# A change to a kernel

A Trainium2 kernel in raw Bass. Each change is traced through the code before it is run; then its result is given, and at the end why.

## The inputs

From the reference program:

~~~python
D_MODEL = 1024
BATCH = 1
SEQ = 512
DEPTH = 1
CHUNK = 64
N_META = 16
LN_EPS = 1e-5
RMS_EPS = 1e-6
HG_HEADS = 8
HG_DK = 128
HG_DV = D_MODEL // HG_HEADS
HG_K_WIDTH = HG_HEADS * HG_DK
HG_V_WIDTH = HG_HEADS * HG_DV
LRU_WIDTH = D_MODEL
LRU_BLOCKS = 8
LRU_BLOCK = LRU_WIDTH // LRU_BLOCKS
CONV_W = 4
LRU_C = 8.0
SPLIT_SIZES = (HG_K_WIDTH, HG_K_WIDTH, HG_V_WIDTH, HG_V_WIDTH, LRU_WIDTH, LRU_WIDTH, D_MODEL, D_MODEL)
IN_COLS = 2 * HG_K_WIDTH + 2 * HG_V_WIDTH + 2 * LRU_WIDTH + 2 * D_MODEL
N_EXPERTS = 64
TOP_K = 6
D_EXPERT = 256
D_SHARED = 256
ROUTED_SCALE = 2.5
EXPERT_BLOCK = 128
DEEPNORM_ALPHA = (2.0 * DEPTH) ** 0.25
DEEPNORM_BETA = (8.0 * DEPTH) ** -0.25
kernel_name = 'hybrid_hgrn2_rglru_moe_block'
~~~

The reference program's inputs, by name, type and shape:

~~~text
x: float32 [1, 512, 1024]
meta_tokens: float32 [16, 1024]
ln_in_g: float32 [1024]
ln_in_b: float32 [1024]
w_in: float32 [1, 1024, 8192]
b_in: float32 [1, 8192]
hg_lb_logits: float32 [2, 1024]
hg_norm_g: float32 [1, 128]
conv_w: float32 [1, 4, 1024]
conv_b: float32 [1, 1024]
lru_wa: float32 [1, 8, 128, 128]
lru_ba: float32 [1, 1024]
lru_wx: float32 [1, 8, 128, 128]
lru_bx: float32 [1, 1024]
lru_lambda: float32 [1, 1024]
w_out: float32 [1, 1024, 1024]
ln1_g: float32 [1, 1024]
ln1_b: float32 [1, 1024]
router_w: float32 [1, 1024, 64]
router_bias: float32 [1, 64]
we_gate: float32 [1, 64, 1024, 256]
we_up: float32 [1, 64, 1024, 256]
we_down: float32 [1, 64, 256, 1024]
ws_gate: float32 [1, 1024, 256]
ws_up: float32 [1, 1024, 256]
ws_down: float32 [1, 256, 1024]
ln2_g: float32 [1, 1024]
ln2_b: float32 [1, 1024]
~~~

## The kernel

This version passes the check below. Parts that the changes do not touch are left out, as marked.

~~~python
from contextlib import ExitStack
import numpy as np
import concourse.bass as bass
from concourse import mybir
P = 128
D = 1024
KB = D // P
META = 16
T = 512
TA = META + T
TT = T // P
HEADS = 8
GROUPS = 8
GQ, GF, GV, GO, GX, GL, GHG, GLRU = range(8)
PAIRS = GROUPS // 2
PARTS = 4
W_ORDER = (GF, GV, GQ, GX, GO, GL, GHG, GLRU)
EARLY = 2
CHUNK = 64
# ... lines 20 to 30 left out
CHUNK_W = 2048
CHUNKS = 3
PAIR = 2
# ... lines 34 to 39 left out
MERGED_CHUNK, NORM_CHUNK = 4, 9
# ... lines 41 to 43 left out
LN_EPS, RMS_EPS = 1e-5, 1e-6
# ... lines 45 to 56 left out
class Steps:
    def __init__(self, eng, sem, base=0):
        self.eng, self.sem, self.base, self.n = eng, sem, base, 0
    def __call__(self, ins):
        self.n += 1
        ins.then_inc(self.sem, 1)
        self.eng.wait_ge(self.sem, self.base + self.n)
    def add(self, ins):
        self.n += 1
        ins.then_inc(self.sem, 1)
    def sync(self):
        self.eng.wait_ge(self.sem, self.base + self.n)
def program(nc, a, out, stop=9, dbg=None):
    with ExitStack() as whole:
        sems = {}
        def sem(name):
            if name not in sems:
                sems[name] = whole.enter_context(nc.semaphore(name))
            return sems[name]
        top = [(nc.sbuf_base + 63) // 64 * 64]
        def sb(name, shape, dt=F32, at=None):
            size = int(np.prod(shape[1:])) * (2 if dt == BF16 else 4)
            if at is None:
                at = top[0]
                top[0] += (size + 63) // 64 * 64
                assert top[0] <= nc.sbuf_usable_end, (name, top[0])
            return nc.alloc_sbuf_tensor_at(name, shape, dt, offset=at)
        pair = [whole.enter_context(nc.psum_tensor(f"pair{i}", [P, 1024], F32)) for i in range(4)]
        banks = [pair[i // 2][:, (i % 2) * 512:(i % 2) * 512 + 512] for i in range(8)]
        mem = {}
        mem["ident"] = sb("ident", [P, P])
        mem["ones"] = sb("ones", [P, P])
        mem["acc"] = sb("acc", [P, TT, D])
        raw_at = top[0]
# ... lines 91 to 99 left out
        mem["h1_rows"] = nc.dram_tensor("h1_rows", (T, D), F32, kind="Internal").ap()
        mem["w_raw"] = sb("w_raw", [P, PAIRS, 2, D])
        after_w = top[0]
        front(nc, a, sem, sb, banks, mem, stop, dbg, top, raw_at, ring_end, phase, after_w)
        if stop <= 2:
            return
        top[0] = phase
        pairs = Pairs(sem, sb, banks, mem, top)
        out_and_route(nc, a, sem, sb, banks, pair, mem, stop, dbg, top, raw_at, pairs)
# ... lines 109 to 111 left out
        if stop <= 4:
            dump(nc, sem, dbg, mem["acc"][:, :, :])
            return
        top[0] = phase
        output_norm(nc, a, sem, sb, mem, out)
def project_out(pe, mem, banks, t, n, j):
    return pe.matmul(banks[2 * (t % 2) + n][:, :], mem["merged"][:, j, t * P:(t + 1) * P],
                     mem["w_raw"][:, j // 2, j % 2, n * 512:(n + 1) * 512], start=(j == 0), stop=(j == HEADS - 1))
def front(nc, a, sem, sb, banks, mem, stop, dbg, top, raw_at, ring_end, phase, after_w):
    ident, ones, acc, merged, w_raw = (mem[n] for n in ("ident", "ones", "acc", "merged", "w_raw"))
    low, low_end = [raw_at], raw_at + MERGED_CHUNK * CHUNK_W * 4
    def sb_low(name, shape):
        at = low[0]
        low[0] += int(np.prod(shape[1:])) * 4
        assert low[0] <= low_end
        return sb(name, shape, at=at)
    top[0] = raw_at + (MERGED_CHUNK + 2) * CHUNK_W * 4
    hT = [sb(f"hT{n}", [P, KB, TA], F32R) for n in range(2)]
    par = [sb(f"par{s}", [P, NCOL]) for s in range(2)]
    lw = [sb(f"lw{s}", [P, 2, P]) for s in range(2)]
    cols = sb("cols", [P, 2, KB])
    cmask = sb("cmask", [P, CHUNK])
    mid, mid_end = [top[0]], phase
    def sb_mid(name, shape):
        at = mid[0]
        mid[0] += (int(np.prod(shape[1:])) * 4 + 63) // 64 * 64
        assert mid[0] <= mid_end, (name, mid, mid_end)
        return sb(name, shape, at=at)
    assert top[0] <= ring_end
# ... lines 141 to 148 stand in the diff
    def load_pair(sp, j, m):
        sp.dma_start(w_raw[:, m], a["w_in"][j, :, m]).then_inc(sem(f"w_here_{m}"), 16)
    def split_hi(act, j, n):
# ... lines 152 to 263 stand in the diff
        b = sb_low("b", [P, TA])
        q = sb_low("q", [P, T])
        eq = sb_low("eq", [P, T])
# ... lines 267 to 273 stand in the diff
        vt = sb("vt", [P, TT, P])
        vm = sb_mid("vm", [META, P])
        sc = sb_low("sc", [P, TT, CHUNK])
        S = sb_low("S", [P, NCH, P])
        vT = sb("vT", [P, TA])
        o2 = vT[:, 0:T]
        rms = sb("rms", [P, T])
        y = sb("y", [P, T])
        xr = sb_mid("xr", [P, CONV_W - 1 + TA])
        xc = sb_mid("xc", [P, TA])
        rr = sb_mid("rr", [P, TA])
        ii = sb_mid("ii", [P, TA])
        la = sb_mid("la", [P, TA])
        pp = sb_mid("pp", [P, TA])
        u = sb_mid("u", [P, TA])
# ... lines 289 to 295 stand in the diff
        split_at = (slice(0, TA // 2), slice(TA // 2, TA))
        wide = {GF: (BF_, BQ_), GV: (BV_, BX_), GX: (BX_, BF_)}
        halves = lambda t: t[:, :].rearrange("p (t h s) -> p t h s", t=TT, h=2)
        of_half = lambda bank: bank[:, 0:TT * CHUNK].rearrange("p (t s) -> p t s", t=TT)
        chunked = lambda t: t.rearrange("p (c s) -> p c s", c=NCH)
# ... lines 301 to 309 stand in the diff
                        sp.wait_ge(sem("w_lo_ready"), GROUPS * (j - 1) + 6 + 2 * m)
                        sp.wait_ge(sem("all_cols_here"), 16)
                    load_pair(sp, j, m)
                    if m == 0 and params:
                        load_params(sp, j, s)
            load_head(1, 1)
            with sp.Fori(1, HEADS // 2) as r:
# ... lines 317 to 324 stand in the diff
                for s in range(2):
                    j = 2 * r + s
                    def project(g, bank=None):
                        n = W_ORDER.index(g)
                        to = [(wide[g][i][:, 0:TA // 2], split_at[i]) for i in range(2)] if bank is None else \
# ... lines 330 to 335 stand in the diff
                                                     start=(k == 0 and m == 0), stop=(k == KB - 1 and m == 2))
                        return last
                    pe.wait_ge(sem("hg_taken"), j + 1)
                    pe.wait_ge(sem("l_taken"), j + 1)
                    project(GF).then_inc(pe_sem["f_done"], 1)
                    pe.wait_ge(sem("o_taken"), j + 1)
                    pe.wait_ge(sem("lru_taken"), j + 1)
                    project(GV).then_inc(pe_sem["v_done"], 1)
                    pe.wait_ge(sem("f_taken"), j + 1)
                    project(GQ, BQ_).then_inc(pe_sem["q_done"], 1)
                    pe.wait_ge(sem("v_taken"), j + 1)
                    pe.wait_ge(sem("ri_taken"), j + 1)
                    for t in range(TT):
                        pe.transpose(BV_[:, t * P:(t + 1) * P], vT[:, META + t * P:META + (t + 1) * P], ident[:])
                    pe.transpose(B7[0:META, 128:256], vT[:, 0:META], ident[:]).then_inc(pe_sem["vt_done"], 1)
                    project(GX).then_inc(pe_sem["x_done"], 1)
                    pe.wait_ge(sem("vt_taken"), j + 1)
                    project(GO, BV_).then_inc(pe_sem["o_done"], 1)
                    pe.wait_ge(sem("q_taken"), j + 1)
                    project(GL, BQ_).then_inc(pe_sem["l_done"], 1)
# ... lines 356 to 358 left out
                    pe.transpose(B7[0:META, 256:384], k_st[:, 0:META], ident[:]).then_inc(pe_sem["kt_done"], 1)
# ... lines 360 to 366 left out
                    last.then_inc(pe_sem["ri_done"], 1)
# ... lines 368 to 375 left out
                    last.then_inc(pe_sem["sc_done"], 1)
# ... lines 377 to 382 left out
                    last.then_inc(pe_sem["kv_done"], 1)
                    pe.wait_ge(sem("x_taken"), j + 1)
                    project(GHG, BF_).then_inc(pe_sem["hg_done"], 1)
# ... lines 386 to 395 left out
                    last.then_inc(pe_sem["out_done"], 1)
                    project(GLRU, BX_).then_inc(pe_sem["lru_done"], 1)
                    pe.wait_ge(sem("o2_ready"), j + 1)
                    pe.matmul(B5[:, 0:T], ones[:], o2, start=True, stop=True).then_inc(pe_sem["rms_done"], 1)
            for name in ("o_taken", "l_taken", "hg_taken", "lru_taken"):
                pe.wait_ge(sem(name), HEADS + 1)
            for j in range(HEADS):
                if j % 2 == 0:
                    pe.wait_ge(sem(f"w_here_{j // 2}"), 16 * (HEADS + 1))
                if j == HEADS - 1:
                    pe.wait_ge(sem("merged_done"), HEADS)
                for t in range(EARLY):
                    for n in range(2):
                        last = project_out(pe, mem, banks, t, n, j)
# ... lines 410 to 419 stand in the diff
                    c = lambda n: par[s][:, n:n + 1]
                    act.wait_ge(sem(f"par_here_{s}"), 16 * r + 16)
                    act.wait_ge(pe_sem["f_done"], j + 1)
                    for of, bank in zip(split_at, wide[GF]):
                        last = act.activation(sig_f[:, of], bank[:, 0:TA // 2], ACT.Sigmoid, bias=c(C_BF))
                    last.then_inc(sem("f_taken"), 1)
                    split_hi(act, j, 4)
                    act.wait_ge(sem("f_ready"), j + 1)
                    act.activation(u[:], f[:], ACT.Ln).then_inc(sem("lf_ready"), 1)
                    act.wait_ge(pe_sem["v_done"], j + 1)
                    for of, bank in zip(split_at, wide[GV]):
                        last = act.activation(vT[:, of], bank[:, 0:TA // 2], ACT.Identity, bias=c(C_BV))
                    last.then_inc(sem("v_taken"), 1)
                    split_hi(act, j, 5)
                    act.wait_ge(pe_sem["q_done"], j + 1)
                    act.activation(q[:], BQ_[:, 0:T], ACT.Silu, bias=c(C_BQ)).then_inc(sem("q_taken"), 1)
                    split_hi(act, j, 6)
                    act.wait_ge(pe_sem["vt_done"], j + 1)
                    act.activation(vm[:], B7[0:META, 128:256], ACT.Copy)
                    act.activation(vt[:].rearrange("p t c -> p (t c)"), BV_[:, 0:T], ACT.Copy).then_inc(sem("vt_taken"), 1)
# ... lines 440 to 448 left out
                    act.wait_ge(pe_sem["x_done"], j + 1)
# ... lines 450 to 453 left out
                    act.wait_ge(pe_sem["o_done"], j + 1)
                    act.activation(sg[0][:], BV_[:, 0:T], ACT.Silu, bias=c(C_BG)).then_inc(sem("o_taken"), 1)
                    split_hi(act, j + 1, 0)
                    act.wait_ge(pe_sem["l_done"], j + 1)
                    act.activation(gx[:], BQ_[:, 0:T], ACT.Identity, bias=c(C_BL)).then_inc(sem("l_taken"), 1)
                    act.wait_ge(pe_sem["kt_done"], j + 1)
                    act.activation(kTm[:], B7[0:META, 256:384], ACT.Copy)
                    act.activation(kT[:].rearrange("p t c -> p (t c)"), B4[:, 0:T], ACT.Copy).then_inc(sem("kt_taken"), 1)
                    split_hi(act, j + 1, 1)
                    act.wait_ge(pe_sem["ri_done"], j + 1)
                    act.activation(rr[:, 0:META], B7[:, 32:48], ACT.Sigmoid, bias=c(C_BA))
                    act.activation(rr[:, META:TA], B5[:, 0:T], ACT.Sigmoid, bias=c(C_BA))
                    act.activation(ii[:, 0:META], B7[:, 48:64], ACT.Sigmoid, bias=c(C_BI))
                    act.activation(ii[:, META:TA], B6[:, 0:T], ACT.Sigmoid, bias=c(C_BI)).then_inc(sem("ri_taken"), 1)
                    act.wait_ge(sem("ri_taken"), j + 2)
                    act.wait_ge(sem("gelu_arg"), j + 1)
                    act.activation(gt[:], gt[:], ACT.Sigmoid, scale=GELU_B).then_inc(sem("gelu_sig"), 1)
                    act.activation(la[:], rr[:], ACT.Exp, scale=own[s][:, 2:3])
                    act.activation(pp[:], rr[:], ACT.Tanh, scale=own[s][:, 3:4]).then_inc(sem("a_ready"), 1)
                    act.wait_ge(pe_sem["hg_done"], j + 1)
                    act.activation(sg[1][:], BF_[:, 0:T], ACT.Sigmoid, bias=c(C_BHG)).then_inc(sem("hg_taken"), 1)
                    split_hi(act, j + 1, 2)
                    act.wait_ge(pe_sem["out_done"], j + 1)
                    act.activation(halves(o2)[:, :, 0], of_half(B4), ACT.Square)
                    act.activation(halves(o2)[:, :, 1], of_half(B6), ACT.Square).then_inc(sem("o2_ready"), 1)
                    act.wait_ge(pe_sem["lru_done"], j + 1)
                    act.activation(sg[2][:], BX_[:, 0:T], ACT.Sigmoid, bias=c(C_BLRU)).then_inc(sem("lru_taken"), 1)
                    split_hi(act, j + 1, 3)
                    act.wait_ge(sem("u2_ready"), j + 1)
                    act.activation(pp[:], pp[:], ACT.Sqrt, scale=2.0).then_inc(sem("u_root"), 1)
                    act.wait_ge(pe_sem["rms_done"], j + 1)
                    act.activation(rms[:], B5[:, 0:T], ACT.Sqrt, bias=eps[:], scale=1.0 / P).then_inc(sem("rms_ready"), 1)
        @block.vector
# ... lines 487 to 492 stand in the diff
            v.wait_ge(sem("all_cols_here"), 16)
            st0(v.tensor_scalar(lam[:, 5], all_cols[:, 0], -1.0, None, ALU.mult))
            st0.add(v.tensor_scalar(lam[:, 2], lam[:, 5], 0.0, None, ALU.max))
# ... lines 496 to 501 stand in the diff
            st0(v.tensor_scalar(t_, e_, 2.0, None, ALU.add))
            st0(v.reciprocal(t_, t_))
            st0(v.tensor_tensor(t_, t_, e_, ALU.mult))
            st0(v.tensor_tensor(s2, t_, t_, ALU.mult))
            st0(v.tensor_scalar(ac, s2, 2.0 / 15, 2.0 / 13, ALU.mult, ALU.add))
            for n in (11, 9, 7, 5, 3, 1):
                st0(v.tensor_tensor(ac, ac, s2, ALU.mult))
                st0(v.tensor_scalar(ac, ac, 2.0 / n, None, ALU.add))
            st0(v.tensor_tensor(ac, ac, t_, ALU.mult))
# ... lines 511 to 519 stand in the diff
                    st = Steps(v, sem("dve2_step"), N * j + st0.n)
                    c = lambda n: par[s][:, n:n + 1]
                    v.wait_ge(sem(f"par_here_{s}"), 16 * r + 16)
                    st(v.tensor_copy(own[s][:], derived[:, bass.ds(j, 1)].rearrange("p a n -> p (a n)")))
                    v.wait_ge(sem("f_taken"), j + 1)
                    st(v.tensor_scalar(f[:], sig_f[:], own[s][:, 1:2], own[s][:, 0:1], ALU.mult, ALU.add))
                    v.tensor_scalar(kk[:], f[:], -1.0, 1.0, ALU.mult, ALU.add).then_inc(sem("f_ready"), 1)
                    v.wait_ge(sem("lf_ready"), j + 1)
                    st(v.tensor_tensor_scan(b[:], reset[:], u[:], 0.0, ALU.mult, ALU.add))
                    b4 = b[:, META:TA].rearrange("p (c i s) -> p c i s", c=NCH, i=NSUB)
                    mid = b4[:, :, :, SUB // 2 - 1:SUB // 2]
                    bc = chunked(b[:, META:TA])
                    st.add(v.tensor_tensor(chunked(k_st[:, META:TA]), bc[:, :, CHUNK - 1:CHUNK].broadcast_to([P, NCH, CHUNK]),
                                           bc, ALU.subtract))
                    v.tensor_tensor(k_st[:, 0:META], b[:, META - 1:META].broadcast_to([P, META]), b[:, 0:META],
                                    ALU.subtract).then_inc(sem("kst_arg"), 1)
                    for i in range(NSUB):
                        n = SUB * (i + 1)
                        st.add(v.tensor_tensor(k_in[:, i, :, 0:n], mid[:, :, i].broadcast_to([P, NCH, n]),
                                               bc[:, :, 0:n], ALU.subtract))
                    v.tensor_tensor(eq[:].rearrange("p (c i s) -> p (c i) s", c=NCH, i=NSUB),
                                    b4.rearrange("p c i s -> p (c i) s"),
                                    mid.rearrange("p c i s -> p (c i) s").broadcast_to([P, NCH * NSUB, SUB]),
                                    ALU.subtract).then_inc(sem("args_ready"), 1)
# ... lines 544 to 569 left out
                    v.wait_ge(pe_sem["sc_done"], j + 1)
# ... lines 571 to 573 left out
                    v.wait_ge(pe_sem["kv_done"], j + 1)
# ... lines 575 to 586 left out
                    st(v.reciprocal(u[:], u[:]))
# ... lines 588 to 593 left out
                    st(v.tensor_tensor(gx[:], gx[:], pp[:, META:TA], ALU.mult))
                    v.wait_ge(sem("lru_taken"), j + 2)
                    st(v.tensor_tensor(gx[:], gx[:], sg[2][:], ALU.mult))
                    v.wait_ge(sem("rms_ready"), j + 1)
                    st(v.reciprocal(y[:], rms[:]))
                    for h, bank in enumerate((B4, B6)):
                        st(v.scalar_tensor_tensor(halves(y)[:, :, h], of_half(bank), c(C_NG), halves(y)[:, :, h],
                                                  ALU.mult, ALU.mult))
                    v.wait_ge(sem("o_taken"), j + 2)
# ... lines 603 to 619 stand in the diff
                for n in range(PARTS):
                    split_lo(pool, j + 1, n)
    if stop <= 2:
        dump(nc, sem, dbg, merged[:, :, :])
def load_chunk(sp, a, sem, to, name, expert, c):
    src = a["w_gate_up"][expert, :, c] if c < 2 else a["w_down"][expert]
# ... lines 626 to 628 left out
def raw_here(u, c):
    return f"raw_here_{u // PAIR}_{c}"
class Pairs:
    def __init__(self, sem, sb, banks, mem, top):
        self.sem, self.mem = sem, mem
        both = range(PAIR)
        self.half = [slice(SLOTS * s, SLOTS * s + SLOTS) for s in both]
        self.Sb = [sb(f"Sb{b}", [P, TT, PAIR, SLOTS], BF16) for b in both]
        self.idx_f = [sb(f"idx_f{b}", [P, 1]) for b in both]
        self.idx = [sb(f"idx{b}", [P, 1], I32) for b in both]
        self.w_next = [sb(f"w_next{b}", [P, 1]) for b in both]
# ... lines 640 to 656 left out
    def build(self, v, b, item):
        at = self.mem["slot_of"][:, bass.ds(item, PAIR)].rearrange("p u t -> p t u")\
            .rearrange("p t (u s) -> p t u s", s=1)
        row = self.mem["iota"][:].rearrange("p (t u s) -> p t u s", t=1, u=1)
        v.tensor_tensor(self.Sb[b][:], row.broadcast_to([P, TT, PAIR, SLOTS]),
                        at.broadcast_to([P, TT, PAIR, SLOTS]), ALU.is_equal).then_inc(self.sem("S_built"), 1)
# ... lines 663 to 669 left out
        sem, GU, half = self.sem, self.GU, self.half
# ... lines 671 to 678 left out
    def gather(self, pool, p, b):
        pool.wait_ge(self.sem("idx_ready"), p + 1)
        pool.sem_inc(self.sem("gather_begun"), 1)
# ... lines 682 to 697 left out
def out_and_route(nc, a, sem, sb, banks, pair, mem, stop, dbg, top, raw_at, pairs):
    ident, ones, acc, merged, raw = (mem[n] for n in ("ident", "ones", "acc", "merged", "raw"))
# ... lines 700 to 702 left out
    low = [place]
    def sb_first(name, shape):
        at = low[0]
        low[0] += (int(np.prod(shape[1:])) * 4 + 63) // 64 * 64
        assert low[0] <= top[0], name
        return sb(name, shape, at=at)
# ... lines 709 to 714 left out
    before = sb_first("before", [P, P])
# ... lines 716 to 721 left out
    stats = sb_first("stats1", [P, TT, 2, 6])
    mv = sb_first("mv1", [P, TT, 2])
    rs = sb_first("rs1", [P, TT, 2])
    late = [raw_at + NORM_CHUNK * CHUNK_W * 4]
    def sb_late(name, shape):
        at = late[0]
        late[0] += (int(np.prod(shape[1:])) * 4 + 63) // 64 * 64
        assert late[0] <= raw_at + RING * CHUNK_W * 4, name
        return sb(name, shape, at=at)
# ... lines 731 to 740 left out
    norm = sb_late("norm", [P, TT, 2])
# ... lines 742 to 753 left out
    with nc.Block() as block:
        R, PO, W_, SM = banks[0], banks[1], banks[6], banks[7]
        @block.sync
        def _(sp):
            sp.dma_start(g1[:], a["norm_rows"][2:3].broadcast_to([P, D])).then_inc(sem("ln1_here"), 16)
            sp.dma_start(b1[:], a["norm_rows"][3:4].broadcast_to([P, D])).then_inc(sem("ln1_here"), 16)
            for t, n in ((rw, "router_w"), (rbias, "router_bias"), (before, "before"), (before2, "before2"),
                         (steps64, "steps64"), (steps4, "steps4"), (e_col, "e_col"), (iota, "iota"),
                         (onehot, "onehot"), (tok, "tok")):
                src = a[n].broadcast_to([P, E]) if n == "router_bias" else a[n]
                sp.dma_start(t[:], src).then_inc(sem("route_here"), 16)
            sp.dma_start(ws_gu[:], a["ws_gate_up"]).then_inc(sem("shared_here"), 16)
            sp.dma_start(ws_dn[:], a["ws_down"]).then_inc(sem("shared_here"), 16)
            sp.dma_start(pairs.tok_row[:], a["tok_row"]).then_inc(sem("tok_row_here"), 16)
            def ring(slot):
                load_chunk(sp, a, sem, raw[:, slot], raw_here(slot // CHUNKS, slot % CHUNKS), PAIR + slot // CHUNKS,
                           slot % CHUNKS)
            def first_pair(s, c):
                load_chunk(sp, a, sem, first[:, PAIR * c + s], f"first_here_{c}", s, c)
            for slot in range(NORM_CHUNK):
                if slot not in (MERGED_CHUNK, MERGED_CHUNK + 1):
                    ring(slot)
            for t in range(TT):
                sp.wait_ge(sem("h1_ready"), t + 1)
                sp.dma_start(h1_rows[t * P:(t + 1) * P], acc[:, t]).then_inc(sem("h1_stored"), 16)
            sp.wait_ge(sem("mix_done"), TT)
            for slot in (MERGED_CHUNK, MERGED_CHUNK + 1, NORM_CHUNK):
                ring(slot)
            sp.wait_ge(sem("shared_up_done"), 4)
            for c in range(2):
                for s in range(PAIR):
                    first_pair(s, c)
            sp.wait_ge(sem("tables_read"), 1)
            first_pair(1, 2)
            sp.wait_ge(sem("shared_done"), TT)
            first_pair(0, 2)
            for slot in range(NORM_CHUNK + 1, RING):
                ring(slot)
        @block.tensor
        def _(pe):
# ... lines 794 to 886 left out
        def _(act):
            def root(t):
                act.wait_ge(sem("var1_ready"), t + 1)
                act.activation(rs[:, t, 1:2], rs[:, t, 0:1], ACT.Sqrt).then_inc(sem("std1_ready"), 1)
            def take(t):
                act.wait_ge(sem("h1T_done"), t + 1)
                act.activation(h1T[:, :, t * P:(t + 1) * P], pair[2 + t % 2][:, :].rearrange("p (k c) -> p k c", k=KB),
                               ACT.Copy).then_inc(sem("h1T_taken"), 1)
            for t in range(EARLY):
                root(t)
            root(2)
            take(0)
            take(1)
            root(3)
            take(2)
            take(3)
            act.wait_ge(sem("logits_done"), 1)
            act.activation(sc[:].rearrange("p t e -> p (t e)"), R[:, 0:TT * E], ACT.Sigmoid).then_inc(sem("scores_ready"), 1)
            act.wait_ge(sem("shared_up_done"), 1)
            act.activation(aT[:, 0], banks[2][:, :], ACT.Silu).then_inc(sem("silu_ready"), 1)
            act.wait_ge(sem("pwT_done"), 1)
            act.activation(pwT[:].rearrange("p t c -> p (t c)"), PO[:, :], ACT.Copy).then_inc(sem("pwT_ready"), 1)
            act.wait_ge(sem("shared_up_done"), 3)
            act.activation(aT[:, 1], banks[3][:, :], ACT.Silu).then_inc(sem("silu_ready"), 1)
            pairs.take_x(act, 0, 0)
        @block.vector
        def _(v):
            st = Steps(v, sem("route_step"))
            each = lambda x, n=E: x.broadcast_to([P, TT, n])
            def mixed(t):
# ... lines 917 to 923 left out
                v.tensor_scalar(rs[:, t, 0:1], mv[:, t, 1:2], LN_EPS, None, ALU.add).then_inc(sem("var1_ready"), 1)
            def normed(t):
                v.wait_ge(sem("std1_ready"), t + 1)
                st(v.reciprocal(rs[:, t, 0:1], rs[:, t, 1:2]))
                st(v.scalar_tensor_tensor(acc[:, t], acc[:, t], mv[:, t, 0:1], g1[:], ALU.subtract, ALU.mult))
                v.scalar_tensor_tensor(acc[:, t], acc[:, t], rs[:, t, 0:1], b1[:], ALU.mult, ALU.add)\
                 .then_inc(sem("h1_ready"), 1)
# ... lines 931 to 974 left out
            def activated(j):
                v.wait_ge(sem("silu_ready"), j + 1)
                v.wait_ge(sem("shared_up_done"), 2 * j + 2)
                v.tensor_tensor(aT[:, j], aT[:, j], banks[4 + j][:, :], ALU.mult).then_inc(sem("a_shared_ready"), 1)
# ... lines 979 to 1013 left out
        def _(pool):
            pairs.gather(pool, 0, 0)
            pairs.gather(pool, 1, 1)
    if stop <= 3:
        dump(nc, sem, dbg, acc[:, :, :])
def experts(nc, a, sem, mem, pairs):
    ident, acc, raw, first = (mem[n] for n in ("ident", "acc", "raw", "first"))
    GU, XT, Y, SUM, AT = pairs.GU, pairs.XT, pairs.Y, pairs.SUM, pairs.AT
    half, both = pairs.half, range(PAIR)
# ... lines 1023 to 1026 left out
    with nc.Block() as block:
        @block.sync
        def _(sp):
            with sp.Fori(1, pairs.quads(sp)) as q:
                for h in both:
                    us = [PAIR * h + s for s in both]
                    e = [sp.value_load(mem["expert_of"][0:1, bass.ds(QUAD * q + PAIR + u, 1)], min_val=0, max_val=E - 1)
                         for u in us]
                    last = PAIR * q + h + 1 - PAIR
                    for c in range(2):
                        sp.wait_ge(sem("gu_done"), 2 * last + c + 1)
                        for u, expert in zip(us, e):
                            load_chunk(sp, a, sem, raw[:, ring_slot(u, c)], raw_here(u, c), expert, c)
                    sp.wait_ge(sem("y_done"), 2 * last + 2)
                    for u, expert in zip(us, e):
                        load_chunk(sp, a, sem, raw[:, ring_slot(u, 2)], raw_here(u, 2), expert, 2)
        @block.tensor
        def _(pe):
# ... lines 1045 to 1109 left out
        def _(act):
            def one(p, b):
                act.wait_ge(sem("gu_done"), 2 * p + 2)
                act.activation(act_s[:], GU[:, 0:F], ACT.Silu).then_inc(sem("silu2_ready"), 1)
                pairs.take_x(act, p + 1, 1 - b)
                act.wait_ge(sem("at_done"), p + 1)
                act.activation(aT[:].rearrange("p j s -> p (j s)"), AT, ACT.Copy).then_inc(sem("aT_ready"), 1)
                act.wait_ge(sem("w_ready"), p + 1)
                for m in range(2):
                    act.wait_ge(sem("y_done"), 2 * p + m + 1)
                    act.activation(y_hi[:, m * 512:(m + 1) * 512], Y[m], ACT.Copy, scale=w_now[:, 0:1])\
                       .then_inc(sem("y_hi_ready"), 1)
            one(0, 0)
            with act.Fori(0, pairs.quads(act)) as q:
                for h in both:
                    one(PAIR * q + h + 1, 1 - h)
        @block.vector
        def _(v):
# ... lines 1128 to 1140 left out
            def look_and_part(p, b):
# ... lines 1142 to 1144 left out
                for m in range(2):
                    cols = slice(m * 512, (m + 1) * 512)
                    v.wait_ge(sem("y_hi_ready"), 2 * p + m + 1)
                    v.scalar_tensor_tensor(y_lo[:, cols], Y[m], w_now[:, 0:1], y_hi[:, cols].bitcast(F32),
                                           ALU.mult, ALU.subtract).then_inc(sem("y_ready"), 1)
            v.sem_inc(sem("sum_free"), ADDS)
# ... lines 1151 to 1167 left out
        def _(pool):
            pairs.gather(pool, 2, 0)
            n_quads = pairs.quads(pool)
            with pool.Fori(0, n_quads) as q:
                for h in both:
                    pairs.gather(pool, PAIR * q + h + 3, 1 - h)
            pool.wait_ge(sem("xg_here_0"), 16 * n_quads + 32)
            pool.wait_ge(sem("xg_here_1"), 16 * n_quads + 16)
def output_norm(nc, a, sem, sb, mem, out):
    acc = mem["acc"]
    g2 = sb("g2", [P, D])
    b2 = sb("b2", [P, D])
    stats = sb("stats2", [P, TT, 2, 6])
    mv = sb("mv2", [P, TT, 2])
    rs = sb("rs2", [P, TT, 2])
    with nc.Block() as block:
        @block.sync
        def _(sp):
            sp.dma_start(g2[:], a["norm_rows"][4:5].broadcast_to([P, D])).then_inc(sem("ln2_here"), 16)
            sp.dma_start(b2[:], a["norm_rows"][5:6].broadcast_to([P, D])).then_inc(sem("ln2_here"), 16)
            for t in range(TT):
                sp.wait_ge(sem("out_ready"), t + 1)
                sp.dma_start(out[t * P:(t + 1) * P], acc[:, t]).then_inc(sem("stored"), 16)
            sp.wait_ge(sem("stored"), 16 * TT)
        @block.scalar
        def _(act):
            for t in range(TT):
                act.wait_ge(sem("var2_ready"), t + 1)
                act.activation(rs[:, t, 1:2], rs[:, t, 0:1], ACT.Sqrt).then_inc(sem("std2_ready"), 1)
        @block.vector
        def _(v):
            st = Steps(v, sem("ln2_step"))
            def stats_of(t):
                st(v.bn_stats(stats[:, t, 0], acc[:, t, 0:512]))
                st(v.bn_stats(stats[:, t, 1], acc[:, t, 512:1024]))
                st(v.bn_aggr(mv[:, t], stats[:, t]))
                v.tensor_scalar(rs[:, t, 0:1], mv[:, t, 1:2], LN_EPS, None, ALU.add).then_inc(sem("var2_ready"), 1)
            stats_of(0)
            for t in range(TT):
                if t + 1 < TT:
                    stats_of(t + 1)
                v.wait_ge(sem("std2_ready"), t + 1)
                st(v.reciprocal(rs[:, t, 0:1], rs[:, t, 1:2]))
                st(v.tensor_scalar(acc[:, t], acc[:, t], mv[:, t, 0:1], rs[:, t, 0:1], ALU.subtract, ALU.mult))
                v.wait_ge(sem("ln2_here"), 32)
                st(v.tensor_tensor(acc[:, t], acc[:, t], g2[:], ALU.mult))
                v.tensor_tensor(acc[:, t], acc[:, t], b2[:], ALU.add).then_inc(sem("out_ready"), 1)
def dump(nc, sem, dbg, ap):
    with nc.Block() as block:
        @block.sync
        def _(sp):
            sp.dma_start(dbg, ap).then_inc(sem("dumped"), 16)
            sp.wait_ge(sem("dumped"), 16)
# ... lines 1221 to 1276 left out
~~~

## The check

Each version is built for the chip and then run in the instruction-level simulator with its race detector on. The run must end, and the outputs must be finite and agree with the reference within bounds. A version can fail by a data race, a semaphore race, a deadlock, NaN or inf, wrong values, a read of memory that it has not written, or a refusal by the build. The simulator fills memory that was never written with NaN and refuses most reads of bytes that still belong to an earlier tile. The race detector takes semaphore waits and drains, with what follows from them, as order. Queue order serves between TensorE's matmuls and transposes, except in the row-tile case below; on another engine it does not order a compute instruction's write after an earlier compute instruction's read, whatever the distance. It also counts as data races, when nothing orders them, two engines on one PSUM bank and 32-partition quadrant, reads included; two matmuls from different row tiles of one tiling mode into one bank and quadrant; and two Pool instructions in which different Q7 cores both read or both write the same 16 partitions, the cores being counted from each operand's start partition. A wait on an engine's compute instruction covers its earlier compute instructions. Most reads of SBUF or PSUM bytes last written under another tensor's name are refused, padding included.

## Change 1, to the kernel above

~~~diff
--- before.py
+++ after.py
@@ -141,8 +141,6 @@
     top[0] = after_w
     w = sb("w_parts", [P, PARTS, 2, D], F32R)
     reset = sb("reset", [P, TA])
-    g_row = sb("g_row", [P, D], at=low_end + 4 * T * 4)
-    b_row = sb("b_row", [P, D], at=low_end + 6 * T * 4)
     def load_params(sp, j, s):
         sp.dma_start(par[s][:], a["head_cols"][j]).then_inc(sem(f"par_here_{s}"), 16)
         sp.dma_start(lw[s][:], a["lru_w"][j]).then_inc(sem(f"lw_here_{s}"), 16)
@@ -152,112 +150,24 @@
         act.wait_ge(sem(f"w_here_{n // 2}"), 16 * j + 16)
         act.activation(w[:, n % PARTS, 0], w_raw[:, n // 2, n % 2], ACT.Copy).then_inc(sem("w_hi_ready"), 1)
     def split_lo(pool, j, n):
-        pool.wait_ge(sem("w_hi_ready"), GROUPS * j + n + 1)
+        pool.wait_ge(sem("w_hi_ready"), GROUPS * j + n)
         pool.tensor_tensor(w[:, n % PARTS, 1], w_raw[:, n // 2, n % 2], w[:, n % PARTS, 0].bitcast(F32),
                            ALU.subtract).then_inc(sem("w_lo_ready"), 1)
-    def residual(eng, st, t):
-        st(eng.tensor_tensor(acc[:, t], acc[:, t], g_row[:], ALU.mult))
-        st(eng.tensor_tensor(acc[:, t], acc[:, t], b_row[:], ALU.add))
-    both = top[0]
-    with nc.Block() as block:
-        xin = sb("xin", [P, TT + 1, D])
-        stats = sb("stats", [P, TT + 1, 2, 6])
-        mv = sb("mv", [P, TT + 1, 2])
-        rs = sb("rs", [P, TT + 1, 2])
-        h = [sb_low(f"h{n}", [P, T]) for n in range(4)]
-        hm = sb_low("hm", [P, KB, META])
-        x_here = [sem(f"x_here{t}") for t in range(TT + 1)]
-        consts, rows_here = sem("consts_here"), sem("rows_here")
-        var_ready, std_ready, xn_ready = sem("var_ready"), sem("std_ready"), sem("xn_ready")
-        tr_ready = sem("tr_ready")
-        @block.sync
-        def _(sp):
-            for t in range(TT):
-                sp.dma_start(xin[:, t], a["x"][t * P:(t + 1) * P]).then_inc(x_here[t], 16)
-            sp.dma_start(xin[0:META, TT], a["meta"]).then_inc(x_here[TT], 16)
-            sp.dma_start(ident[:], a["ident"]).then_inc(consts, 16)
-            sp.dma_start(cols[:, 0:2], a["norm_cols"]).then_inc(consts, 16)
-            sp.dma_start(cmask[:], a["cmask"]).then_inc(consts, 16)
-            sp.dma_start(reset[:], a["reset"]).then_inc(consts, 16)
-            load_pair(sp, 0, 0)
-            load_params(sp, 0, 0)
-            for m in range(1, PAIRS):
-                load_pair(sp, 0, m)
-            sp.dma_start(g_row[:], a["norm_rows"][0:1].broadcast_to([P, D])).then_inc(rows_here, 16)
-            sp.dma_start(b_row[:], a["norm_rows"][1:2].broadcast_to([P, D])).then_inc(rows_here, 16)
-        @block.vector
-        def _(v):
-            st = Steps(v, sem("dve_step"))
-            st.add(v.memset(ones[:], 1.0))
-            for t in range(TT + 1):
-                n = P if t < TT else META
-                v.wait_ge(x_here[t], 16)
-                st.add(v.bn_stats(stats[0:n, t, 0], xin[0:n, t, 0:512]))
-                st(v.bn_stats(stats[0:n, t, 1], xin[0:n, t, 512:1024]))
-                st(v.bn_aggr(mv[0:n, t], stats[0:n, t]))
-                v.tensor_scalar(rs[0:n, t, 0:1], mv[0:n, t, 1:2], LN_EPS, None, ALU.add).then_inc(var_ready, 1)
-            for t in range(TT + 1):
-                n = P if t < TT else META
-                v.wait_ge(std_ready, t + 1)
-                st(v.reciprocal(rs[0:n, t, 0:1], rs[0:n, t, 1:2]))
-                v.tensor_scalar(acc[:, t] if t < TT else xin[0:n, t], xin[0:n, t], mv[0:n, t, 0:1], rs[0:n, t, 0:1],
-                                ALU.subtract, ALU.mult).then_inc(xn_ready, 1)
-            v.wait_ge(consts, 64)
-            for k in range(KB):
-                v.wait_ge(sem("h_ready"), k + 1)
-                st(v.tensor_copy(hT[0][:, k, META:TA], h[k % 4][:]))
-                v.tensor_tensor(hT[1][:, k, META:TA], h[k % 4][:], hT[0][:, k, META:TA].bitcast(F32), ALU.subtract)\
-                 .then_inc(sem("h_split"), 1)
-            v.wait_ge(tr_ready, KB + 1)
-            for k in range(KB):
-                st.add(v.tensor_scalar(hm[:, k], banks[4][:, k * META:(k + 1) * META], cols[:, 0, k:k + 1],
-                                       cols[:, 1, k:k + 1], ALU.mult, ALU.add))
-            st.sync()
-            st(v.tensor_copy(hT[0][:, :, 0:META], hm[:]))
-            v.tensor_tensor(hT[1][:, :, 0:META], hm[:], hT[0][:, :, 0:META].bitcast(F32), ALU.subtract)
-        @block.scalar
-        def _(act):
-            for t in range(TT + 1):
-                n = P if t < TT else META
-                act.wait_ge(var_ready, t + 1)
-                act.activation(rs[0:n, t, 1:2], rs[0:n, t, 0:1], ACT.Sqrt).then_inc(std_ready, 1)
-            act.wait_ge(consts, 64)
-            for k in range(KB):
-                act.wait_ge(tr_ready, k + 1)
-                if k >= 4:
-                    act.wait_ge(sem("h_split"), k - 3)
-                act.activation(h[k % 4][:], banks[k % 4][:, 0:T], ACT.Identity, scale=cols[:, 0, k:k + 1],
-                               bias=cols[:, 1, k:k + 1]).then_inc(sem("h_ready"), 1)
-                if k % 2:
-                    split_hi(act, 0, k // 2)
-        @block.tensor
-        def _(pe):
-            pe.wait_ge(consts, 64)
-            pe.wait_ge(xn_ready, TT + 1)
-            for k in range(KB):
-                if k >= 4:
-                    pe.wait_ge(sem("h_ready"), k - 3)
-                for t in range(TT):
-                    last = pe.transpose(banks[k % 4][:, t * P:(t + 1) * P], acc[:, t, k::KB], ident[:])
-                last.then_inc(tr_ready, 1)
-            for k in range(KB):
-                last = pe.transpose(banks[4][:, k * META:(k + 1) * META], xin[0:META, TT, k::KB],
-                                    ident[0:META, 0:META])
-            last.then_inc(tr_ready, 1)
-        @block.gpsimd
-        def _(pool):
-            for n in range(PARTS):
-                split_lo(pool, 0, n)
-    if stop <= 1:
-        dump(nc, sem, dbg, acc[:, :, :])
-        return
-    top[0] = both
     low[0] = raw_at
     with nc.Block() as block:
         all_cols = sb("all_cols", [P, 3, HEADS])
         lam = sb("lam", [P, 6, HEADS])
         derived = sb("derived", [P, HEADS, 4])
         own = [sb(f"own{s}", [P, 4]) for s in range(2)]
+        eps = sb("eps", [P, 1])
+        both = top[0]
+        xin = sb("xin", [P, TT + 1, D])
+        stats = sb("stats", [P, TT + 1, 2, 6])
+        mv = sb("mv", [P, TT + 1, 2])
+        rs = sb("rs", [P, TT + 1, 2])
+        hx = [sb_low(f"hx{n}", [P, T]) for n in range(4)]
+        hm = sb_low("hm", [P, KB, META])
+        top[0], low[0] = both, raw_at
         sig_f = sb_low("sig_f", [P, TA])
         f = sb_low("f", [P, TA])
         kk = sb_low("kk", [P, TA])
@@ -267,7 +177,10 @@
         eb = sb_low("eb", [P, T])
         q_in = sb_low("q_in", [P, T])
         q_st = sb_low("q_st", [P, T])
+        rows_at = low[0]
         k_in = sb_low("k_in", [P, NSUB, NCH, CHUNK])
+        g_row = sb("g_row", [P, D], at=rows_at)
+        b_row = sb("b_row", [P, D], at=rows_at + D * 4)
         k_st = sb("k_st", [P, TA])
         kT = sb("kT", [P, TT, P])
         kTm = sb_mid("kTm", [META, P])
@@ -289,7 +202,6 @@
         gx = sb_mid("gx", [P, T])
         gt = sb_mid("gt", [P, T])
         sg = [sb(f"sg{i}", [P, T]) for i in range(3)]
-        eps = sb("eps", [P, 1])
         BF_, BQ_, BV_, BX_ = banks[0], banks[1], banks[2], banks[3]
         B4, B7 = banks[6], banks[7]
         B5, B6 = banks[4], banks[5]
@@ -301,9 +213,25 @@
         per_head = ("f_done q_done v_done vt_done x_done o_done l_done hg_done lru_done kt_done ri_done sc_done "
                     "kv_done out_done rms_done").split()
         pe_sem = {n: sem("pe_" + n) for n in per_head}
+        order = (TT,) + tuple(range(TT))
+        rows = lambda t: P if t < TT else META
+        normed = lambda t: acc[:, t] if t < TT else xin[0:META, TT]
+        HI_ON_ACT = (2, 5)
         @block.sync
         def _(sp):
             sp.dma_start(all_cols[:], a["all_cols"]).then_inc(sem("all_cols_here"), 16)
+            sp.dma_start(xin[0:META, TT], a["meta"]).then_inc(sem(f"x_here{TT}"), 16)
+            for t in range(TT):
+                sp.dma_start(xin[:, t], a["x"][t * P:(t + 1) * P]).then_inc(sem(f"x_here{t}"), 16)
+                if t == 0:
+                    sp.dma_start(ident[:], a["ident"]).then_inc(sem("ident_here"), 16)
+                    sp.dma_start(cols[:, 0:2], a["norm_cols"]).then_inc(sem("cols_here"), 16)
+            load_pair(sp, 0, 0)
+            load_params(sp, 0, 0)
+            sp.dma_start(cmask[:], a["cmask"]).then_inc(sem("masks_here"), 16)
+            sp.dma_start(reset[:], a["reset"]).then_inc(sem("masks_here"), 16)
+            for m in range(1, PAIRS):
+                load_pair(sp, 0, m)
             def load_head(j, s, params=True):
                 for m in range(PAIRS):
                     if m < 2:
@@ -317,8 +245,25 @@
                 for s in range(2):
                     load_head(2 * r + s, s)
             load_head(HEADS, 0, False)
+            sp.wait_ge(pe_sem["sc_done"], HEADS)
+            sp.dma_start(g_row[:], a["norm_rows"][0:1].broadcast_to([P, D])).then_inc(sem("rows_here"), 16)
+            sp.dma_start(b_row[:], a["norm_rows"][1:2].broadcast_to([P, D])).then_inc(sem("rows_here"), 16)
         @block.tensor
         def _(pe):
+            pe.wait_ge(sem("ident_here"), 16)
+            pe.wait_ge(sem("xn_ready"), 1)
+            for k in range(KB):
+                last = pe.transpose(banks[KB - 1][:, k * META:(k + 1) * META], xin[0:META, TT, k::KB],
+                                    ident[0:META, 0:META])
+            last.then_inc(sem("meta_turned"), 1)
+            for t in range(TT):
+                pe.wait_ge(sem("xn_ready"), t + 2)
+                for k in range(KB):
+                    if t == 0 and k == KB - 1:
+                        pe.wait_ge(sem("meta_split"), 1)
+                    last = pe.transpose(banks[k][:, t * P:(t + 1) * P], acc[:, t, k::KB], ident[:])
+                    if t == TT - 1:
+                        last.then_inc(sem("tr_ready"), 1)
             for name in ("o_taken", "ri_taken", "l_taken", "hg_taken", "lru_taken"):
                 pe.sem_inc(sem(name), 1)
             with pe.Fori(0, HEADS // 2) as r:
@@ -330,6 +275,10 @@
                             [(bank[:, 0:T], slice(META, TA))]
                         pe.wait_ge(sem("w_lo_ready"), GROUPS * j + n + 1)
                         for k in range(KB):
+                            if g == GF:
+                                if k == 0:
+                                    pe.wait_ge(sem("h_ready"), 2)
+                                pe.wait_ge(sem("h_split"), k + 1)
                             for m, (pw, ph) in enumerate(((0, 0), (0, 1), (1, 0))):
                                 for o, of in to:
                                     last = pe.matmul(o, w[:, n % PARTS, pw, k * P:(k + 1) * P], hT[ph][:, k, of],
@@ -410,10 +359,36 @@
             last.then_inc(sem("mix_done"), EARLY)
         @block.scalar
         def _(act):
+            def root(i):
+                t, n = order[i], rows(order[i])
+                act.wait_ge(sem("var_ready"), i + 1)
+                act.activation(rs[0:n, t, 1:2], rs[0:n, t, 0:1], ACT.Sqrt).then_inc(sem("std_ready"), 1)
+            def norm(i):
+                t, n = order[i], rows(order[i])
+                act.wait_ge(sem("scale_ready"), i + 1)
+                act.activation(normed(t), xin[0:n, t], ACT.Identity, scale=rs[0:n, t, 0:1], bias=rs[0:n, t, 1:2])\
+                   .then_inc(sem("xn_ready"), 1)
             act.wait_ge(sem("eps_ready"), 1)
             act.wait_ge(sem("lam_ready"), 1)
             act.activation(lam[:, 1], lam[:, 0], ACT.Exp)
             act.activation(derived[:, :, 0], derived[:, :, 1], ACT.Sigmoid).then_inc(sem("elam_ready"), 1)
+            root(0)
+            for i in range(TT):
+                root(i + 1)
+                norm(i)
+            norm(TT)
+            act.wait_ge(sem("cols_here"), 16)
+            for k in range(KB):
+                act.wait_ge(sem("tr_ready"), k + 1)
+                if k >= 4:
+                    act.wait_ge(sem("h_split"), k - 3)
+                act.activation(hx[k % 4][:], banks[k][:, 0:T], ACT.Identity, scale=cols[:, 0, k:k + 1],
+                               bias=cols[:, 1, k:k + 1]).then_inc(sem("h_ready"), 1)
+                if k in HI_ON_ACT:
+                    act.wait_ge(sem("h_ready"), k + 1)
+                    act.activation(hT[0][:, k, META:TA], hx[k % 4][:], ACT.Copy).then_inc(sem("h_hi"), 1)
+                if k in (1, 4, 7):
+                    split_hi(act, 0, (1, 4, 7).index(k) + 1)
             with act.Fori(0, HEADS // 2) as r:
                 for s in range(2):
                     j = 2 * r + s
@@ -487,6 +462,7 @@
         def _(v):
             N = 38
             st0 = Steps(v, sem("dve2_step"))
+            st0.add(v.memset(ones[:], 1.0))
             st0.add(v.memset(k_in[:], 0.0))
             st0.add(v.memset(xr[:, 0:3], 0.0))
             v.memset(eps[:], RMS_EPS).then_inc(sem("eps_ready"), 1)
@@ -496,6 +472,33 @@
             st0.add(v.tensor_tensor(derived[:, :, 1], all_cols[:, 1], all_cols[:, 2], ALU.subtract))
             st0(v.tensor_tensor(lam[:, 0], lam[:, 5], all_cols[:, 0], ALU.min))
             v.sem_inc(sem("lam_ready"), 1)
+            def stats_of(i):
+                t, n = order[i], rows(order[i])
+                v.wait_ge(sem(f"x_here{t}"), 16)
+                st0.add(v.bn_stats(stats[0:n, t, 0], xin[0:n, t, 0:512]))
+                st0(v.bn_stats(stats[0:n, t, 1], xin[0:n, t, 512:1024]))
+                st0(v.bn_aggr(mv[0:n, t], stats[0:n, t]))
+                v.tensor_scalar(rs[0:n, t, 0:1], mv[0:n, t, 1:2], LN_EPS, None, ALU.add).then_inc(sem("var_ready"), 1)
+            def scale_of(i):
+                t, n = order[i], rows(order[i])
+                v.wait_ge(sem("std_ready"), i + 1)
+                st0(v.reciprocal(rs[0:n, t, 0:1], rs[0:n, t, 1:2]))
+                v.scalar_tensor_tensor(rs[0:n, t, 1:2], mv[0:n, t, 0:1], -1.0, rs[0:n, t, 0:1],
+                                       ALU.mult, ALU.mult).then_inc(sem("scale_ready"), 1)
+            stats_of(0)
+            for i in range(TT):
+                stats_of(i + 1)
+                scale_of(i)
+                if i == 1:
+                    col = lambda n: cols[:, n].rearrange("p (k m) -> p k m", m=1).broadcast_to([P, KB, META])
+                    v.wait_ge(sem("cols_here"), 16)
+                    v.wait_ge(sem("meta_turned"), 1)
+                    st0(v.tensor_tensor(hm[:], banks[KB - 1][:, 0:P].rearrange("p (k m) -> p k m", k=KB), col(0), ALU.mult))
+                    st0(v.tensor_tensor(hm[:], hm[:], col(1), ALU.add))
+                    st0(v.tensor_copy(hT[0][:, :, 0:META], hm[:]))
+                    v.tensor_tensor(hT[1][:, :, 0:META], hm[:], hT[0][:, :, 0:META].bitcast(F32), ALU.subtract)\
+                     .then_inc(sem("meta_split"), 1)
+            scale_of(TT)
             v.wait_ge(sem("elam_ready"), 1)
             e_, t_, s2, ac = lam[:, 1], lam[:, 3], lam[:, 4], lam[:, 5]
             st0.add(v.tensor_scalar(derived[:, :, 1], derived[:, :, 0], -1.0, 1.0, ALU.mult, ALU.add))
@@ -511,9 +514,17 @@
             st0(v.tensor_tensor(ac, ac, lam[:, 2], ALU.add))
             st0.add(v.tensor_scalar(derived[:, :, 2], ac, -8.0, None, ALU.mult))
             st0(v.tensor_scalar(derived[:, :, 3], ac, 8.0, None, ALU.mult))
-            v.wait_ge(sem("rows_here"), 32)
-            for t in range(TT // 2):
-                residual(v, st0, t)
+            for k in range(KB):
+                v.wait_ge(sem("h_ready"), k + 1)
+                if k in HI_ON_ACT:
+                    v.wait_ge(sem("h_hi"), HI_ON_ACT.index(k) + 1)
+                else:
+                    st0(v.tensor_copy(hT[0][:, k, META:TA], hx[k % 4][:]))
+                v.tensor_tensor(hT[1][:, k, META:TA], hx[k % 4][:], hT[0][:, k, META:TA].bitcast(F32), ALU.subtract)\
+                 .then_inc(sem("h_split"), 1)
+            v.wait_ge(sem("w_hi_ready"), 1)
+            v.tensor_tensor(w[:, 1, 1], w_raw[:, 0, 1], w[:, 1, 0].bitcast(F32), ALU.subtract).then_inc(sem("w_lo_ready"), 1)
+            v.wait_ge(sem("masks_here"), 32)
             with v.Fori(0, HEADS // 2) as r:
                 for s in range(2):
                     j = 2 * r + s
@@ -603,17 +614,23 @@
                     st(v.tensor_tensor(y[:], y[:], sg[0][:], ALU.mult))
                     v.wait_ge(sem("hg_taken"), j + 2)
                     st(v.tensor_tensor(y[:], y[:], sg[1][:], ALU.mult))
-                    v.wait_ge(sem("residual_done"), 1)
                     v.tensor_tensor(merged[:, bass.ds(j, 1), :].rearrange("p a t -> p (a t)"), y[:], gx[:],
                                     ALU.add).then_inc(sem("merged_done"), 1)
                     assert st.n == N, st.n
+            st1 = Steps(v, sem("residual_step"))
+            v.wait_ge(sem("rows_here"), 32)
+            for t in range(TT):
+                st1(v.tensor_tensor(acc[:, t], acc[:, t], g_row[:], ALU.mult))
+                st1(v.tensor_tensor(acc[:, t], acc[:, t], b_row[:], ALU.add))
         @block.gpsimd
         def _(pool):
-            gst = Steps(pool, sem("pool_step"))
-            pool.wait_ge(sem("rows_here"), 32)
-            for t in range(TT // 2, TT):
-                residual(pool, gst, t)
-            pool.sem_inc(sem("residual_done"), 1)
+            pool.wait_ge(sem("w_here_0"), 16)
+            pool.tensor_copy(w[:, 0, 0], w_raw[:, 0, 0]).then_inc(sem("w_hi_first"), 1)
+            pool.wait_ge(sem("w_hi_first"), 1)
+            pool.tensor_tensor(w[:, 0, 1], w_raw[:, 0, 0], w[:, 0, 0].bitcast(F32), ALU.subtract).then_inc(sem("w_lo_ready"), 1)
+            pool.wait_ge(sem("w_lo_ready"), 2)
+            for n in range(2, PARTS):
+                split_lo(pool, 0, n)
             with pool.Fori(0, HEADS) as j:
                 for n in range(PARTS, GROUPS):
                     split_lo(pool, j, n)
~~~

### Trace

1. Hunks in the diff's order.
- `g_row` and `b_row` leave the old place after `low_end`.
- `split_lo` waits `w_hi_ready` one lower. `residual` and the whole first Block go, with `consts_here`, `stop <= 1` and their waits.
- `eps` moves up. `xin`, `stats`, `mv`, `rs`, `hx`, `hm` are laid out at `both`/`raw_at`, then both cursors are reset so head tensors share those bytes.
- `g_row`, `b_row` now lie at `rows_at`, over `k_in`.
- SP: input, weight, mask loads move in; row loads come last, after `sc_done`.
- PE: transposes into all 8 banks; GF waits on `h_ready`/`h_split`.
- ACT: roots, norms, `hx`, two hi copies, `split_hi` 1 to 3.
- DVE: `ones`, stats, scales, meta split, `h_split`, lo part 1; residual at the end.
- Pool: hi and lo of part 0, then lo 2 and 3.

2. `w_hi_ready` numbering. ACT no longer makes hi part 0 of head 0, so its counts are 1, 2, 3 for parts 1 to 3 (k = 1, 4, 7), then part 4 makes 4. `split_lo(j, n)` waits `GROUPS * j + n`: part 2 waits 2, part 4 waits 4, part (1,0) waits 8, the last (8,3) waits 67. ACT's total is 3 + 64 = 67. The counts agree.

3. Start order and deadlock. DVE runs `stats_of(0)`, `stats_of(1)`, `scale_of(0)`; ACT runs `root(0)`, `root(1)`, `norm(0)`. The order is (4, 0, 1, 2, 3), so `xn_ready` 1 is meta. PE turns meta into bank 7 and increments `meta_turned`. At i = 1 DVE waits for it, which needs `norm(0)` and SP's load of `ident`, so it arrives. PE waits `meta_split` only at t = 0, k = 7. The final `norm(TT)` needs `scale_of(TT)`, issued after the loop. ACT's earlier waits `eps_ready` and `lam_ready` are met before DVE reaches the stats. No cycle.

4. `rs` traffic. ACT writes column 1 from column 0 and increments `std_ready`; DVE overwrites column 0 with the reciprocal, waits by `st0`, then writes column 1 as mean × −1 × 1/std. Its read of column 1 finished under that `st0` wait. ACT reads both after `scale_ready`. Then scale·x + bias equals (x − mean)/std, the ScalarE affine form in the Trainium skill's "ScalarE: Activation LUTs". Values hold.

5. PSUM. DVE reads bank 7 for meta while PE writes other banks; PE waits `meta_split` before touching bank 7. ACT reads bank k after `tr_ready` k + 1, which is the fourth transpose of that bank. Could GF hit bank 0 or 1 under ACT's read? `pe.wait_ge(sem("h_ready"), 2)` stands before its first matmul. Banks 2 to 7 are touched again only after GF's wait for `h_split` 8, and that implies `h_ready` 8. Closed.

6. `hx` ring. At k = 4 ACT waits `h_split` 1, at k = 7 waits 4. ACT itself reads hx[2] for its hi copy at k = 2 and rewrites it at k = 6. That write follows `h_split` 3, which DVE raises after `h_hi` 1, so the read is ordered first. k = 5 uses hx[1], not rewritten as `hx` later. DVE's indices are `h_hi` 1 and 2. Closed.

7. Overlays. `hx` covers bytes 0 to 8192 and `hm` 8192 to 8704 of the low area; `sig_f`, `f`, `kk`, `b` and `q` cover them later. All of these are written after `f_done`, and GF waits for `h_split` 8 and follows `meta_split`, so every old reader is done. `xin` lies under `k_st`, `kT`, `vt`, `vT`, `rms`, `y`, `sg`, with the same chain through `xn_ready`, PE and `f_done`.

8. Rows over `k_in`. `rows_at` is 3 × 2112 + 2112 + 5 × 2048 = 18688. The rows take 8192 bytes. `NSUB` is in an omitted line; 4 would match exactly. SP waits `sc_done` at `HEADS`, after the last PE scores, and DVE and ACT writes of `k_in` precede those. DVE reads the rows after `rows_here` 32. The residual then multiplies and adds all four tiles in place, with PE's reads of `acc` long ordered before. If `NSUB` were smaller, `sc` could be hit; its value is not shown.

9. Space. After `both`, the input buffers take 20480 + 256 + 64 + 64 = 20864 bytes, and the small tensors now ahead of them take 128 + 192 + 128 + 128 + 64 = 640. The head tensors after `both` take 18560. The peak therefore grows by 640 bytes. `phase` is set in omitted lines, so the total cannot be formed; a small risk stays.

10. `w_lo_ready`. Formerly Pool alone incremented it. Now two engines make the first two increments:
`pool.tensor_tensor(w[:, 0, 1], ...).then_inc(sem("w_lo_ready"), 1)` after `w_here_0`, and
`v.tensor_tensor(w[:, 1, 1], ...).then_inc(sem("w_lo_ready"), 1)` after `v.wait_ge(sem("w_hi_ready"), 1)`.
PE's GF of head 0 has n = 0 and waits `w_lo_ready` ≥ 1, meaning to get Pool's part 0. Can DVE's increment be the one that meets it?

11. What orders Pool's first increment before DVE's? Besides its own steps, DVE waits on `all_cols_here`, `x_here`, `std_ready`, `cols_here`, `meta_turned`, `elam_ready`, `h_ready`, `h_hi` and `w_hi_ready`: DMA, ACT and PE. None comes from Pool. ACT's split of part 1 waits `w_here_0`, a DMA, and ACT's preceding waits also contain nothing from Pool. PE's earlier waits contain none either. So Pool could be still at its copy when DVE raises the semaphore to 1. PE would then pass and read `w[:, 0, 1]` or `w[:, 0, 0]` unready. The Trainium skill's "The Big Picture" page says engines run in parallel and synchronize only through semaphores.

12. Does `pool.wait_ge(sem("w_lo_ready"), 2)` close this? It orders only Pool's later increments after both firsts, so waits at 2 and above are sound. It leaves the wait at 1 open. In practice timing favours Pool: it does two operations of 1024 elements, while DVE must finish eight `h_split` passes. A run would probably give the right numbers, but the order is not established by any wait.

13. Remaining semaphores. `masks_here` and `rows_here` are waited at full totals of 32. `x_here` and `cols_here` are single DMAs. `h_ready`, `h_hi`, `w_hi_ready` come from ACT alone, `h_split` from DVE alone. SP's waits at 6 and 8 for head 1 come after the first two. These close.

14. Weighing. The arithmetic, banks and overlays close. The one fault found is that the wait for 1 on `w_lo_ready` can be met by either Pool's or DVE's unordered increment. That fits a semaphore race, and the same missing edge would permit a data race on `w[:, 0]`, but the ambiguous count is met first. The unseen space total and `NSUB` are lesser risks. The forecast is a semaphore race at GF's first wait.

Verdict before the run: it fails with a semaphore race (chance of passing: 24 in 100).

### Result

The version failed with a semaphore race.

~~~text
SemaphoreRace: DVE (I-1526) increments semaphore 130:w_lo_ready from 1 to 2 and is not ordered after PE (I-323)'s wait for it >= 1, which can be met by Pool (I-1893) (incremented it to 1) and also by this update: on hardware the wait may pass after either.
~~~

## Trying a fix

Steps 10 to 12 found this. I-323 is PE's wait for 1 in GF, I-1893 Pool's increment of `w_lo_ready`, I-1526 DVE's. DVE's must be ordered after Pool's; the wait belongs before it, since `pool.wait_ge(sem("w_lo_ready"), 2)` comes too late for that.

~~~diff
--- before.py
+++ after.py
@@ -524,4 +524,5 @@
                  .then_inc(sem("h_split"), 1)
             v.wait_ge(sem("w_hi_ready"), 1)
+            v.wait_ge(sem("w_lo_ready"), 1)
             v.tensor_tensor(w[:, 1, 1], w_raw[:, 0, 1], w[:, 1, 0].bitcast(F32), ALU.subtract).then_inc(sem("w_lo_ready"), 1)
             v.wait_ge(sem("masks_here"), 32)
~~~

DVE now raises the count to 2 only after Pool has raised it to 1, so PE's wait for 1 always means part 0. Pool needs only `w_here_0` before its first increment, so no cycle arises, and every total stays as it was. The space total and `NSUB` rest on left-out lines, and another race could have been hidden, but the build got as far as running. The patch should pass. Chance of passing: 87 in 100.

The patched version passed the check.

The pass confirms the added wait; the patched version was not run on a chip. It cures the fault, giving up only the freedom of DVE's part 1 subtract, and of what follows it on DVE, to precede Pool's part 0 subtract. "Pool needs only `w_here_0`" leaves out `pool.wait_ge(sem("w_hi_first"), 1)`, which Pool's own copy meets, so the absence of a cycle holds.

## Why change 1 failed

The message reports a case of this rule: a wait for at least a count races with an update that could also meet it and is ordered neither after the wait nor after the increments that the wait counted. Before the change Pool alone incremented `w_lo_ready`, so each count named its part.

A chip could be harmed: the Trainium skill's "The Big Picture" page says engines synchronize only through semaphores. If DVE came first, PE could read `w[:, 0]` before Pool finished it. Neither version was run on a chip.

The trace in hindsight. Steps 10 and 11 decided it, by naming two producers of `w_lo_ready` and finding no Pool edge among DVE's waits. Step 12 rightly saw that the wait for 2 leaves the wait for 1 open, and expected Pool to come first, as the message shows.

The data race on `w[:, 0]` that step 14 derives from the same missing edge was not reported in the failing run, and the patched version has none.

Steps 8 and 9 left open whether the rows fit over `k_in`, since `NSUB` is not shown, and whether the space suffices; the patched version passed with that layout unchanged, which settles both for the check. Step 2's total of 67 relies partly on the left-out split of part 7.

To carry over. When a change gives a counting semaphore a second producer, check each wait on it: every increment that could meet the wait but is not meant to must be ordered after the wait, or after the increments that the wait counts. Otherwise the count does not say whose work is done.
